# A change to a kernel

A Trainium2 kernel in raw Bass. Each change is traced through the code before it is run; then its result is given, and at the end why.

## The inputs

From the reference program:

~~~python
D_MODEL = 1024
BATCH = 1
SEQ = 512
DEPTH = 1
CHUNK = 64
Q_BLOCK = 128
ROPE_THETA = 500000.0
EPS = 1e-6
NEG = -1e30
MLA_HEADS = 8
MLA_Q_LORA = 384
MLA_KV_LORA = 256
MLA_NOPE = 64
MLA_ROPE = 32
MLA_V = 64
DSA_HEADS = 8
DSA_HEAD_DIM = 64
DSA_ROT = DSA_HEAD_DIM // 4
IDX_HEADS = 8
IDX_DIM = 64
IDX_ROT = IDX_DIM // 4
DSA_TOPK_MAX = 256
N_GROUPS = 8
EXPERTS_PER_GROUP = 4
N_EXPERTS = N_GROUPS * EXPERTS_PER_GROUP
EXPERT_FF = 256
TOPK_IN_GROUP = 2
IN_SIZES = (
    MLA_Q_LORA,
    MLA_KV_LORA,
    MLA_ROPE,
    DSA_HEADS * DSA_HEAD_DIM,
    DSA_HEADS * DSA_HEAD_DIM,
    DSA_HEADS * DSA_HEAD_DIM,
    IDX_HEADS * IDX_DIM,
    IDX_DIM,
    IDX_HEADS,
    D_MODEL,
    D_MODEL,
)
IN_WIDTH = sum(IN_SIZES)
N_META = 16
CONV_WIDTH = D_MODEL
CONV_KERNEL = 31
RWKV_HEAD = 64
RWKV_HEADS = D_MODEL // RWKV_HEAD
RWKV_WIDTH = RWKV_HEADS * RWKV_HEAD
DECAY_LORA = 64
ICLR_LORA = 64
GATE_LORA = 160
D_FF = 2816
FFN_KERNEL = 3
ALPHA = (2.0 * DEPTH) ** 0.25
def setup_inputs(seed=0):
    out = dict(first_inputs(seed))
    for name, value in second_inputs(seed + 1).items():
        if name != "x":
            out[name + "_2"] = value
    return out
def setup_inputs(seed=0):
    import zlib
    import numpy as np
    out = dict(_drawn_inputs(seed))
    spreads = {}
    factors = {'mla_q_norm_g': 2.944, 'b_router_group': 2.857, 'b_router_expert': 3.609}
    for name, (base, spread) in spreads.items():
        noise = np.random.default_rng([zlib.crc32(name.encode()), seed]).standard_normal(out[name].shape)
        drawn = base * np.exp(spread * noise) if base else spread * noise
        out[name] = __import__('jax').numpy.asarray(drawn.astype(out[name].dtype))
    for name, factor in factors.items():
        out[name] = (out[name] * factor).astype(out[name].dtype)
    return out
~~~

## The kernel

This version passes the check below. Parts that the changes do not touch are left out, as marked.

~~~python
import itertools
from contextlib import ExitStack
import numpy as np
import concourse.bass as bass
from concourse import mybir
F32 = mybir.dt.float32
F32R = mybir.dt.float32r
ALU = mybir.AluOpType
ACT = mybir.ActivationFunctionType
AX = mybir.AxisListType.X
P = 128
D = 1024
KD = D // P
T1 = 512
META = 16
T2 = T1 + META
T3 = T1 + 4
O3 = T2 - T3
# ... lines 19 to 23 left out
HEADS = 8
NOPE, ROPE_D = 64, 32
HD = 64
# ... lines 27 to 30 left out
D_FF = 2816
NF = D_FF // P
ALPHA = 2.0 ** 0.25
RH = 16
CH = 64
# ... lines 36 to 43 left out
SLAB0, _n = {}, 0
for _name, _c in SLAB_COUNTS:
    SLAB0[_name] = _n
# ... lines 47 to 78 left out
EPS_RMS, EPS_LN, EPS_GN = 0, 1, 2
# ... lines 80 to 129 left out
    kt, nt = -(-k // P), -(-n // width)
# ... lines 131 to 167 left out
    up = blocks(a["ffn_up_2"][0])
# ... lines 169 to 204 left out
def halves(t):
    return [(0, t)] if t <= 512 else [(0, t // 2), (t // 2, t)]
def fold(ap, t):
    return ap.rearrange("p (h w) -> p h w", h=len(halves(t)))
def program(nc, x_t, slabs, moe_slabs, params_d, router_bias, const0, const1, const2, meta_rows, final_row, out):
    top = ExitStack()
    with top:
        count = [0]
        first_sems = []
        def sem(name, first=None):
            count[0] += 1
            if first is None:
                return top.enter_context(nc.semaphore(name))
            first_sems.append(nc.alloc_semaphore(name=name))
            return first_sems[-1]
        def sbt(ctx, name, shape, dt=F32):
            return ctx.enter_context(nc.sbuf_tensor(name, shape, dt))
# ... lines 222 to 228 left out
        acc = [top.enter_context(nc.psum_tensor(f"acc{j}", [P, 2, 512], F32)) for j in range(4)]
# ... lines 230 to 235 left out
        def link(e, eng, ins):
            c = chains[e]
            c[1] += 1
            ins.then_inc(c[0], 1)
            eng.wait_ge(c[0], c[1])
        def k0(name, n=P, at=0):
            return c0[:, C0[name] + at:C0[name] + at + n]
        def pcol(name, k, rows=P):
            return par[0:rows, PCOL[name] + k:PCOL[name] + k + 1]
        def A(j, t, rows=P, r0=0):
            n = len(halves(t))
            return acc[j][r0:r0 + rows, 0:n, 0:t // n]
        issued, used = [0], [0]
        freed_by = {}
# ... lines 250 to 253 left out
        def load_slabs(sp, name=None):
# ... lines 255 to 259 left out
            for n in range(issued[0], stop):
                if n - RING in split_rank:
                    sp.wait_ge(lo_made, split_rank[n - RING] + 1)
                elif n >= RING:
                    sp.wait_ge(*freed_by[n - RING])
# ... lines 265 to 269 left out
        x_hi, x_lo, x_count = sem("x_hi_made"), sem("x_lo_made"), [0]
        x_scaled, x_full, fin_count = sem("x_scaled"), sem("x_full"), [0]
        split_rank = {}
        for name, cnt in SLAB_COUNTS:
            if name not in ("w_uq", "w_uk", "w_uv", "wa_up", "g_up"):
                for i in range(cnt):
                    split_rank[SLAB0[name] + i] = len(split_rank)
        in_split = list(split_rank)
        def slab_range(*names):
# ... lines 279 to 290 stand in the diff
            def act(self, act, n):
                if self.first is None:
                    self.first = self.next = n
                if n < self.next:
                    return
                self.next = n + 1
                slab_wait(act, n)
                before = split_rank[n] - self.depth
                if before >= split_rank[self.first]:
                    act.wait_ge(*freed_by[in_split[before]])
                nc.scalar.activation(self.hi[split_rank[n] % self.depth][:, :], ring[n % RING][:, :], ACT.Copy).then_inc(hi_made, 1)
            def pool(self, pool, n):
                if self.next_low is not None and n < self.next_low:
                    return
                self.next_low = n + 1
                pool.wait_ge(hi_made, split_rank[n] + 1)
                at = split_rank[n] % self.depth
                nc.gpsimd.tensor_tensor(self.lo[at][:, :], ring[n % RING][:, :], self.hi[at][:, :].bitcast(F32),
                                        ALU.subtract).then_inc(lo_made, 1)
            def begin(self, act, names, *operands):
                n = slab_range(*names)[0]
                self.act(act, n)
                x = operands[0]
                x.act(act, 0, x.kt // 2)
                self.act(act, n + 1)
                x.act(act, x.kt // 2, x.kt)
                for x in operands[1:]:
                    x.act(act)
# ... lines 319 to 325 left out
            def wait(self, pe, n):
                pe.wait_ge(lo_made, split_rank[n] + 1)
                return self.hi[split_rank[n] % self.depth], self.lo[split_rank[n] % self.depth]
        class Operand:
            def __init__(self, ctx, tag, kt, t, hi=None, lo=None):
                self.kt = kt
                self.hi, self.lo = (x if x is not None else sbt(ctx, f"{tag}_x{n}", [P, kt, t], F32R)
                                    for n, x in (("hi", hi), ("lo", lo)))
            def start(self, x, finish=None):
                self.x, self.base, self.finish = x, x_count[0], finish
                x_count[0] += self.kt
                if finish:
                    self.fin = fin_count[0]
                    fin_count[0] += self.kt
            def act(self, act, first=0, end=None):
                for k in range(first, end or self.kt):
                    if not self.finish:
                        nc.scalar.activation(self.hi[:, k, :], self.x(k), ACT.Copy).then_inc(x_hi, 1)
                        continue
                    scaling, func, gain, bias = self.finish
                    act.wait_ge(x_scaled, self.fin + k + 1)
                    if func is None:
                        nc.scalar.activation(self.hi[:, k, :], self.x(k), ACT.Copy).then_inc(x_hi, 1)
                        act.sem_inc(x_full, 1)
# ... lines 350 to 361 stand in the diff
                    if self.finish:
                        self.finish[0](k).then_inc(x_scaled, 1)
                        if k:
                            low(k - 1)
                    else:
                        low(k)
                if self.finish:
                    low(self.kt - 1)
            def wait(self, pe, k):
                pe.wait_ge(x_lo, self.base + k + 1)
        class Split:
            def __init__(self, hi, lo):
                self.hi, self.lo = hi, lo
            def wait(self, pe, k):
                pass
        class Tiles:
            def __init__(self, tiles):
                self.tiles = tiles
# ... lines 380 to 383 left out
        def tile_loop(act, w, stages, each, ahead=2, until=None):
            need = [t for name, kt, nt in stages for t in schedule(name, kt, nt)][:until]
            done = 0
            for i in range(len(need)):
                while done < min(i + ahead + 1, len(need)):
                    for n in need[done]:
                        w.act(act, n)
# ... lines 391 to 399 stand in the diff
                if isinstance(freed, list):
                    if first + i >= slots:
                        pe.wait_ge(freed[(first + i) % slots], (first + i) // slots)
                elif prior and i < slots:
                    pe.wait_ge(prior[0], prior[1] - slots + i + 1)
                elif first + i >= slots:
                    pe.wait_ge(freed, first + i - slots + 1)
                for k in range(kt):
# ... lines 408 to 410 left out
                    n, at = SLAB0[name] + b // 8, b % 8 * P
# ... lines 412 to 415 left out
                    else:
                        if b % 8 == 0:
                            hi, lo = w.wait(pe, n)
                        if i == 0:
                            x.wait(pe, k)
# ... lines 421 to 437 left out
        def normalize(tag, src, dst, kt, t, mean, gain, bias=None, eps=EPS_RMS, func=None, sent=None, left=None, enter=None, split=None):
            centre = bias is not None
            summed, centred, squared, sq_used, rooted, scaled = norm_sems
# ... lines 441 to 444 left out
            with ExitStack() as ctx:
# ... lines 446 to 448 left out
                with block() as b:
# ... lines 450 to 475 left out
                    def _(act):
# ... lines 477 to 491 left out
                        nc.scalar.activation(fold(std[:, :], t), A(1, t), ACT.Sqrt,
                                             bias=k0("eps", 1, eps)).then_inc(rooted, 1)
                        if split and enter:
                            split[0].act(act, split[0].ahead(split[1])[1])
                        if centre and not left:
                            for k in range(kt):
                                wait(act, scaled, k + 1)
                                ins = nc.scalar.activation(dst(k), dst(k), func or ACT.Identity, scale=gain(k),
                                                           bias=bias(k))
# ... lines 501 to 503 left out
                    def _(dve):
                        if centre:
                            wait(dve, summed, 1)
                            for k in range(kt):
                                nc.vector.tensor_tensor(fold(dst(k), t), fold(src(k), t), A(0, t),
                                                        ALU.subtract).then_inc(centred, 1)
                        wait(dve, rooted, 1)
# ... lines 511 to 513 left out
                        elif centre:
                            wait(dve, centred, kt)
                            wait(dve, squared, kt)
                            for k in range(kt):
                                nc.vector.tensor_tensor(dst(k), dst(k), rstd[:, :], ALU.mult).then_inc(scaled, 1)
                        else:
                            for k in range(kt):
                                nc.vector.scalar_tensor_tensor(out=dst(k), in0=src(k), scalar=gain(k),
                                                               in1=rstd[:, :], op0=ALU.mult, op1=ALU.mult)
                    if sent:
                        @b.sync
                        def _(sp):
                            done, stored, to = sent
                            for k in range(kt):
# ... lines 528 to 533 stand in the diff
        def first_block(first, xt):
            with ExitStack() as c1x:
                c1_at = -(-nc.sbuf_base // 32) * 32
                c1 = sbt(c1x, "c1", [P, N1])
                def k1(name, n=P, at=0):
                    return c1[:, C1[name] + at:C1[name] + at + n]
# ... lines 540 to 550 left out
                def arrived(eng, k):
                    if k == 0:
                        eng.wait_ge(c0_here, 16)
                    eng.wait_ge(x_here[k], 16)
                c1_here = sem("c1_here", True)
                with ExitStack() as mix:
# ... lines 557 to 559 left out
                    normalize("mix", lambda k: xt[:, k, :], lambda k: h[:, k, :], KD, T1, k0("mean1024"),
                              None, left=mix_rstd, enter=(load, arrived), split=(in_w, "c_q"))
# ... lines 562 to 571 left out
        def enter_second(x1, gain, xm, h, c2, turned, w, at):
# ... lines 573 to 575 left out
            added, gained, squared, centred, eased, rooted, normed = (sem("ent_" + n) for n in (
# ... lines 577 to 614 left out
                            mm = nc.tensor.transpose(bank(k)[:, t * P:(t + 1) * P], y[t][:, k * P:(k + 1) * P], k0("ident"))
# ... lines 616 to 677 left out
        def attention_part(att, mix, xt, h, k1, mix_rstd, c1_here, in_ctx, w, tables_at):
# ... lines 679 to 704 left out
            FIRST_ROPE, KR = 5, 10
# ... lines 706 to 885 left out
            up_ready, up_out, va_ready = sem("up_ready", True), sem("up_out", True), sem("va_ready", True)
# ... lines 887 to 949 left out
                        nc.tensor.matmul(acc[1][64:96, 1, :], k0("mean1024", 32), sq[k % 4][:, :], start=(k == 0),
                                         stop=(k == KD - 1)).then_inc(tallied, 1)
# ... lines 952 to 956 left out
                    pe_tiles(pe, w, "w_out", KD, KD, yx, T1, xo_ready, xo_out, then=behind, prior=(oy_out, 16))
# ... lines 958 to 979 left out
                    tile_loop(act, w, [("w_out", KD, 8)], take)
# ... lines 981 to 1076 left out
                    def low(p):
                        o = pairs[p][0][4]
                        dve.wait_ge(o_hi, p + 1)
                        nc.vector.tensor_tensor(to(p, o.lo), obank(p), to(p, o.hi).bitcast(F32), ALU.subtract).then_inc(o_lo, 1)
# ... lines 1081 to 1158 left out
                        mm = nc.tensor.transpose(by_token[:, tok, :], lgt[:, tok * P:(tok + 1) * P], k0("ident")[0:96, 0:96])
# ... lines 1160 to 1171 left out
                            nc.tensor.matmul(acc[3][:, 1, 8 * tok:8 * tok + 8], k1("before" if t == tok else "ones"),
                                             hot[:, t, :], start=(t == 0), stop=(t == tok))
# ... lines 1174 to 1271 left out
        def experts(mx, xt, x1, h, k1, for_seam):
# ... lines 1273 to 1277 left out
            AHEAD, RAW = MOE_AHEAD, MOE_RAW
# ... lines 1279 to 1343 left out
                            mm = nc.tensor.transpose(bank(5 + k // 4)[:, k % 4 * P:k % 4 * P + P], rows[:, k * P:(k + 1) * P], k0("ident"))
# ... lines 1345 to 1366 left out
                                mm = nc.tensor.transpose(bank(4)[:, f * P:(f + 1) * P], hid[e % 2][:, f * P:(f + 1) * P], k0("ident"))
# ... lines 1368 to 1542 left out
                    pool.sem_inc(y_free, 1)
                    fetch(0)
                    groups(pool, body)
        def second_block(pool_of_h, r_at, spare_at, h, c2, wa, enter):
# ... lines 1547 to 1554 stand in the diff
            here = lambda: -(-nc.sbuf_base // 32) * 32
            k_at = here()
            k = sbt(rx, "rw_k", [P, KD, T2])
            v_at = here()
            v = sbt(rx, "rw_v", [P, KD, T2])
            last_y = sem("last_y_stored")
            with ExitStack() as wx:
                with ExitStack() as cx:
                    cp = sbt(cx, "cp", [P, KD, TAPS - 1 + T2])
                    cv_at = here()
                    cv = sbt(cx, "cv", [P, KD, T2])
                    w = Weights(cx, "h", 3)
                    enter(w, k_at)
                    wc = wx.enter_context(nc.sbuf_tensor("rw_wc", [P, KD, 8], F32, side="right"))
                    a = wx.enter_context(nc.sbuf_tensor("rw_a", [P, KD, T2], F32, side="right"))
                    a_at = nc.sbuf_top
                    convolution_and_keys(cx, w, cp, cv, cv_at, v_at, a_at, wa, xg, h, r, k, v, a, wc, k2, last_y)
                recurrence(r, k, v, h, a, a, wc, k2, kk_r, last_y)
                with ExitStack() as mx:
# ... lines 1574 to 1580 stand in the diff
            count = dict(SLAB_COUNTS)
            at_tile = dict(zip(names, itertools.accumulate([0] + [count[n] for n in names])))
            MIX, KEY, VAL, GATE, OUT = (at_tile[n] for n in ("rw_r", "rw_k", "rw_v", "gate_a", "conv_out"))
            N_MIX = GATE - MIX
            mixed_in = ([r[:, i, :] for i in range(8)] + [k[:, i, :] for i in range(8)] + [v[:, i, :] for i in range(8)]
                        + [wa[:, :]] + [xg[:, i, :] for i in range(2)])
            ready, freed = sem("cv_ready"), [sem("cv_freed_even"), sem("cv_freed_odd")]
            slot = lambda i: A(i % 2, T2)
            free = lambda ins, i: ins.then_inc(freed[i % 2], 1)
            wait_free = lambda eng, i: eng.wait_ge(freed[i % 2], i // 2 + 1)
            wait_ready = lambda eng, i: eng.wait_ge(ready, i + 1)
# ... lines 1592 to 1594 left out
            s_made, summed, centred, squared, q_made, sq_summed, cv_rooted = (sem("cv_" + n) for n in (
# ... lines 1596 to 1598 left out
            tanhed, up_here, up_ready, up_read = sem("tanhed"), sem("wu_here"), sem("wu_ready"), sem("wu_read")
            ksq_made, ksq_used, rooted, bounded, inverted, owned = (sem("kk_" + n) for n in ("sq", "summed", "root", "bounded", "inverted", "owned"))
# ... lines 1601 to 1610 left out
            hi_at = -(-nc.sbuf_base // 32) * 32
            with ExitStack() as nx, block() as b:
                hx = Operand(nx, "h", KD, T2, lo=nc.alloc_sbuf_tensor_at("h_xlo", [P, KD, T2], F32R, offset=a_at))
                hx.start(lambda q: h[:, q, :])
                over = lambda n, i: nc.alloc_sbuf_tensor_at(n, [P, T2], F32, offset=hi_at + 4 * T2 * i)
# ... lines 1616 to 1619 left out
                late = sbt(nx, "late", [P, 3, T2])
# ... lines 1621 to 1921 left out
                    nc.gpsimd.tensor_copy(own[:, :, :], k0("ident")[0:16, 0:16].unsqueeze(2).to_broadcast([16, 16, 64])).then_inc(owned, 1)
# ... lines 1923 to 1960 left out
        def recurrence(r, k, v, kk, a, o, wc, k2, kk_r, last_y):
# ... lines 1962 to 1971 left out
            X_, M_, MT_, BACK = 0, 2, 4, 6
# ... lines 1973 to 2065 left out
            with ExitStack() as nx, block() as b:
# ... lines 2067 to 2090 left out
                JOINT = (X_, BACK)
                OUT = (BACK + 1, BACK)
                KEYED = (X_, M_)
# ... lines 2094 to 2101 left out
                    def items(ti):
                        for q in range(8):
                            for c, (c0_, cn) in enumerate(tiles[ti][2]):
                                yield q, c, c0_, cn
# ... lines 2106 to 2604 left out
        def group_norm_and_gate(xt, r, k, v, o, xg, k2, h, w):
# ... lines 2606 to 2609 left out
            with ExitStack() as nx, block() as b:
# ... lines 2611 to 2660 left out
                def _(act):
# ... lines 2662 to 2672 left out
                    for i in range(8):
                        act.wait_ge(scaled, i + 1)
                        nc.scalar.activation(o[:, i, O3:], o[:, i, O3:], ACT.Identity, scale=pcol("lnx_g", i),
                                             bias=pcol("lnx_b", i)).then_inc(shifted, 1)
                @b.vector
                def _(dve):
                    tt = nc.vector.tensor_tensor
# ... lines 2680 to 2687 left out
                    for i in range(8):
# ... lines 2689 to 2695 left out
                        tt(fold(v[:, i, O3:], T3), fold(v[:, i, O3:], T3), A(3, T3), ALU.mult).then_inc(bonus_read, 1)
                    dve.wait_ge(rooted, 1)
                    nc.vector.reciprocal(root[:, :], root[:, :]).then_inc(inverted, 1)
                    for i in range(8):
                        dve.wait_ge(spread, i + 1)
                        tt(fold(o[:, i, O3:], T3), fold(o[:, i, O3:], T3), A(i % 2, T3), ALU.mult).then_inc(scaled, 1)
# ... lines 2702 to 2706 left out
                def _(pool):
                    nc.gpsimd.tensor_copy(own[:, :, :], k0("ident")[0:16, 0:16].unsqueeze(2).to_broadcast([16, 16, 64])).then_inc(owned, 1)
                    w.pool(pool, w.ahead("gate_b")[0])
                    for i in range(8):
# ... lines 2711 to 2713 left out
                        nc.gpsimd.tensor_tensor(o[:, i, O3:], o[:, i, O3:], v[:, i, O3:], ALU.add).then_inc(added, 1)
                    pool.wait_ge(added, 8)
                @b.sync
                def _(sp):
                    h_back = sem("gn_h_back")
# ... lines 2719 to 2725 stand in the diff
            names = ["gate_b", "rw_out", "w_o2"]
            with ExitStack() as px, block() as b:
                hx, ox = Operand(px, "mg", KD, T3), Operand(px, "rwo", KD, T3)
                yx = Operand(px, "wo2", KD, T3, hi=hx.hi, lo=hx.lo)
                hx.start(lambda q: h[:, q, O3:])
# ... lines 2731 to 2736 stand in the diff
                    for name in names:
                        load_slabs(sp, name)
                    sp.wait_ge(back, 16)
                @b.tensor
# ... lines 2741 to 2747 stand in the diff
                    def take(i):
                        if i < 8:
                            act.wait_ge(g_ready, i + 1)
                            nc.scalar.activation(fold(gb[:, i, O3:], T3), A(i % 4, T3), ACT.Sigmoid,
                                                 bias=pcol("b_gate", 8 + i)).then_inc(g_out, 1)
                            ox.act(act, i, i + 1)
                        elif i < 16:
# ... lines 2755 to 2761 stand in the diff
                    ox.dve(dve)
                    for i in range(8):
                        dve.wait_ge(o_ready, i + 1)
                        dve.wait_ge(g_out, 8)
                        nc.vector.tensor_tensor(fold(gb[:, i, O3:], T3), fold(gb[:, i, O3:], T3), A(i % 4, T3),
                                                ALU.mult).then_inc(o_out, 1)
                        if i:
                            yx.low(dve, i - 1)
                    yx.low(dve, 7)
# ... lines 2771 to 2777 stand in the diff
                        w.pool(pool, n)
                    pool.wait_ge(back, 16)
                    for i in range(8):
                        pool.wait_ge(o_out, i + 1)
                        nc.gpsimd.tensor_tensor(y[:, i, O3:], y[:, i, O3:], gb[:, i, O3:], ALU.add).then_inc(y_done, 1)
# ... lines 2783 to 2826 stand in the diff
                            g = t[(2 * f + 1) % 4]
                            nc.scalar.activation(g[:, :], g[:, :], ACT.Silu).then_inc(silued, 1)
                        def round_hid(f):
                            act.wait_ge(hid_made, f + 1)
                            dx.act(act, f, f + 1)
                        def take(i):
                            act.wait_ge(up_ready, i + 1)
                            if i >= 4:
                                act.wait_ge(tapped, i - 3)
                            nc.scalar.activation(fold(up[i % 4][:, 2:2 + T3], T3), A(i % 4, T3), ACT.Copy).then_inc(up_read, 1)
# ... lines 2837 to 2842 left out
                        tile_loop(act, w, [("ffn_up", KD, 2 * NF)], take)
                        for f in range(EARLY, NF):
                            if f == NF - 4:
                                silu(NF - 1)
                                wd.act(act, down[2])
# ... lines 2848 to 2856 stand in the diff
                        for i in range(2 * NF):
                            f = i // 2 + NF * (i % 2)
                            tap = lambda j: par[:, o_w + 3 * f + j:o_w + 3 * f + j + 1]
                            d = t[i % 4][:, :]
                            dve.wait_ge(up_read, i + 1)
# ... lines 2862 to 2868 left out
                            if i % 2 and 0 <= i // 2 - 4 < EARLY:
                                dx.low(dve, i // 2 - 4)
                        for f in range(EARLY, NF):
                            dx.low(dve, f)
# ... lines 2873 to 2884 stand in the diff
                            if f >= NF - 2:
                                wd.pool(pool, down[f - NF + 2])
                            pool.wait_ge(silued, f + 1)
# ... lines 2888 to 2899 stand in the diff
                x1, gain, xm = first_block(first, xt)
                x2r_at = -(-nc.sbuf_base // 32) * 32
                x2r = sbt(second, "x2r", [P, 2, KD, T2])
                spare_at = [-(-nc.sbuf_base // 32) * 32]
# ... lines 2904 to 2906 left out
                wa = sbt(second, "wa", [P, T2])
                def enter(w, at):
# ... lines 2909 to 2924 left out
~~~

## The check

Each version is built for the chip and then run in the instruction-level simulator with its race detector on. The run must end, and the outputs must be finite and agree with the reference within bounds. A version can fail by a data race, a semaphore race, a deadlock, NaN or inf, wrong values, a read of memory that it has not written, or a refusal by the build. The simulator fills memory that was never written with NaN and refuses most reads of bytes that still belong to an earlier tile. The race detector takes semaphore waits and drains, with what follows from them, as order. Queue order serves between TensorE's matmuls and transposes, except in the row-tile case below; on another engine it does not order a compute instruction's write after an earlier compute instruction's read, whatever the distance. It also counts as data races, when nothing orders them, two engines on one PSUM bank and 32-partition quadrant, reads included; two matmuls from different row tiles of one tiling mode into one bank and quadrant; and two Pool instructions in which different Q7 cores both read or both write the same 16 partitions, the cores being counted from each operand's start partition. A wait on an engine's compute instruction covers its earlier compute instructions. Most reads of SBUF or PSUM bytes last written under another tensor's name are refused, padding included.

## Change 1, to the kernel above

~~~diff
--- before.py
+++ after.py
@@ -279,12 +279,13 @@
             table = dict(SLAB_COUNTS)
             return [SLAB0[m] + i for m in names for i in range(table[m])]
         class Weights:
-            def __init__(self, ctx, tag, depth=3, hi_at=None, side="left"):
+            def __init__(self, ctx, tag, depth=3, hi_at=None, side="left", lo_at=None):
                 self.depth = depth
                 own = lambda n: ctx.enter_context(nc.sbuf_tensor(f"{tag}_{n}", [P, 1024], F32R, side=side))
                 self.hi = [own(f"whi{i}") if hi_at is None else
                            nc.alloc_sbuf_tensor_at(f"{tag}_whi{i}", [P, 1024], F32R, offset=hi_at + 4096 * i) for i in range(depth)]
-                self.lo = [own(f"wlo{i}") for i in range(depth)]
+                self.lo = [own(f"wlo{i}") if lo_at is None else
+                           nc.alloc_sbuf_tensor_at(f"{tag}_wlo{i}", [P, 1024], F32R, offset=lo_at + 4096 * i) for i in range(depth)]
                 self.first = self.next_low = None
             def ahead(self, name):
                 return slab_range(name)[:2]
@@ -350,12 +351,12 @@
                     else:
                         nc.scalar.activation(self.hi[:, k, :], self.x(k), func, scale=gain(k), bias=bias(k)).then_inc(x_hi, 1)
                         nc.scalar.activation(self.x(k), self.x(k), func, scale=gain(k), bias=bias(k)).then_inc(x_full, 1)
-            def low(self, dve, k):
-                dve.wait_ge(x_hi, self.base + k + 1)
+            def low(self, eng, k, tensor_tensor=None):
+                eng.wait_ge(x_hi, self.base + k + 1)
                 if self.finish:
-                    dve.wait_ge(x_full, self.fin + k + 1)
-                nc.vector.tensor_tensor(self.lo[:, k, :], self.x(k), self.hi[:, k, :].bitcast(F32),
-                                        ALU.subtract).then_inc(x_lo, 1)
+                    eng.wait_ge(x_full, self.fin + k + 1)
+                (tensor_tensor or nc.vector.tensor_tensor)(self.lo[:, k, :], self.x(k), self.hi[:, k, :].bitcast(F32),
+                                                           ALU.subtract).then_inc(x_lo, 1)
             def dve(self, dve):
                 low = lambda k: self.low(dve, k)
                 for k in range(self.kt):
@@ -391,9 +392,22 @@
                     done += 1
                 if each:
                     each(i)
-        def pe_tiles(pe, w, name, kt, nt, x, t, ready, freed, rows=P, first=0, slots=4, then=None, ahead=None, mid=None, prior=None):
+        def pe_tiles(pe, w, name, kt, nt, x, t, ready, freed, rows=P, first=0, slots=4, then=None, ahead=None, mid=None, prior=None, lead=0):
             n_blocks = nt * kt
-            for i in range(nt):
+            if lead:
+                assert kt == 8 and lead <= w.depth and not first
+                sets = [w.wait(pe, SLAB0[name] + i) for i in range(lead)]
+                for k in range(kt):
+                    x.wait(pe, k)
+                    for i, (hi, lo) in enumerate(sets):
+                        for s, (t0, t1) in enumerate(halves(t)):
+                            for m, (wp, xp) in enumerate([(hi, x.hi), (hi, x.lo), (lo, x.hi)]):
+                                mm = nc.tensor.matmul(acc[i][0:rows, s, 0:t1 - t0], wp[:, k * P:k * P + rows], xp[:, k, t0:t1],
+                                                      start=(k == 0 and m == 0), stop=(k == kt - 1 and m == 2))
+                        if k == kt - 1:
+                            mm.then_inc(ready, 1)
+                            freed_by[SLAB0[name] + i] = (ready, i + 1)
+            for i in range(lead, nt):
                 j = (first + i) % slots
                 if ahead:
                     ahead(first + i)
@@ -528,6 +542,134 @@
                                 sp.wait_ge(done, k + 1)
                                 sp.dma_start(to[:, k, :], dst(k)).then_inc(stored, 16)
                             sp.wait_ge(stored, 16 * kt)
+        RUNNING = {"summed": 1, "guessed": 1, "centred": 8, "squared": 8, "s_done": 1, "q_used": 7, "totalled": 2, "noted": 1,
+                   "mean_diag": 1, "mean_out": 1, "var_made": 1, "rooted": 1, "rstd_diag": 1, "rstd_out": 1, "met": 8}
+        running = {}
+        rounds = [0]
+        class RunningNorm:
+            def __init__(self, tag, ctx, x, t, eps, tiles):
+                self.x, self.t, self.eps = x, t, eps
+                self.S, self.Q, self.sq, self.diag = tiles[0], tiles[1], tiles[2:6], tiles[6:8]
+                self.per = -(-(t // len(halves(t))) // P)
+                self.W = t // len(halves(t)) // self.per
+                self.n = self.per * len(halves(t))
+                self.small = [sbt(ctx, f"{tag}_small{i}", [P, self.n]) for i in range(6)]
+                if not running:
+                    running.update((name, sem("run_" + name)) for name in RUNNING)
+                self.base = {name: n * rounds[0] for name, n in RUNNING.items()}
+                rounds[0] += 1
+            def wait(self, eng, name, n):
+                eng.wait_ge(running[name], self.base[name] + n)
+            def off(self, c):
+                return c // self.per, c % self.per * self.W
+            def chunk(self, c):
+                return slice(c * self.W, (c + 1) * self.W)
+            def pe_guess(self, pe):
+                self.wait(pe, "summed", 1)
+                for s, (lo, hi) in enumerate(halves(self.t)):
+                    mm = nc.tensor.matmul(acc[3][:, s, 0:hi - lo], k0("mean1024"), self.S[:, lo:hi], start=True, stop=True)
+                mm.then_inc(running["guessed"], 1)
+            def pe_total(self, bank, left, first):
+                for c in range(self.n):
+                    mm = nc.tensor.matmul(acc[0][0:self.W, bank, c:c + 1], left[:, self.chunk(c)], k0("mean1024", 1),
+                                          start=first and c == 0, stop=not first and c == self.n - 1)
+                return mm
+            def pe_spread(self, j, diag):
+                for c in range(self.n):
+                    s, at = self.off(c)
+                    mm = nc.tensor.matmul(acc[j][:, s, at:at + self.W], k0("mean1024")[0:self.W, :],
+                                          diag[0:self.W, self.chunk(c)], start=True, stop=True)
+                return mm
+            def pe_end(self, pe):
+                self.wait(pe, "s_done", 1)
+                self.pe_total(0, self.S, True)
+                self.wait(pe, "q_used", 7)
+                self.pe_total(1, self.Q, True)
+                self.wait(pe, "centred", 8)
+                self.pe_total(0, self.x(7), False).then_inc(running["totalled"], 1)
+                self.wait(pe, "squared", 8)
+                self.pe_total(1, self.sq[3], False).then_inc(running["totalled"], 1)
+                self.wait(pe, "mean_diag", 1)
+                self.pe_spread(3, self.diag[0]).then_inc(running["mean_out"], 1)
+                self.wait(pe, "rstd_diag", 1)
+                self.pe_spread(2, self.diag[1]).then_inc(running["rstd_out"], 1)
+            def dve_tile(self, dve, i, evicted):
+                tt, stt = nc.vector.tensor_tensor, nc.vector.scalar_tensor_tensor
+                x, t, S, Q, sq = self.x, self.t, self.S, self.Q, self.sq
+                def centre(k):
+                    stt(out=fold(x(k), t), in0=A(3, t), scalar=-4.0, in1=fold(x(k), t), op0=ALU.mult,
+                        op1=ALU.add).then_inc(running["centred"], 1)
+                def add(k):
+                    self.wait(dve, "centred", k + 1)
+                    link("dve", dve, tt(S, S, x(k), ALU.add))
+                if i == 1:
+                    dve.wait_ge(evicted, 2)
+                    tt(S, x(0), x(1), ALU.add).then_inc(running["summed"], 1)
+                if i == 3:
+                    dve.wait_ge(evicted, 4)
+                    self.wait(dve, "summed", 1)
+                    self.wait(dve, "guessed", 1)
+                    for k in range(4):
+                        centre(k)
+                    link("dve", dve, stt(out=fold(S, t), in0=A(3, t), scalar=-8.0, in1=fold(S, t), op0=ALU.mult, op1=ALU.add))
+                    add(2)
+                    add(3)
+                if i >= 4:
+                    dve.wait_ge(evicted, i + 1)
+                    centre(i)
+                if i == 4:
+                    add(4)
+                    self.wait(dve, "squared", 2)
+                    tt(Q, sq[0], sq[1], ALU.add).then_inc(running["q_used"], 2)
+                for k in {4: (2, 3), 5: (4,), 6: (5, 6)}.get(i, ()):
+                    if k == 4:
+                        add(5)
+                    if k == 5:
+                        self.wait(dve, "centred", 7)
+                        tt(S, S, x(6), ALU.add).then_inc(running["s_done"], 1)
+                    self.wait(dve, "squared", k + 1)
+                    self.wait(dve, "q_used", k)
+                    tt(Q, Q, sq[k % 4], ALU.add).then_inc(running["q_used"], 1)
+            def dve_end(self, dve):
+                tt, ts, W, n = nc.vector.tensor_tensor, nc.vector.tensor_scalar, self.W, self.n
+                mean, mm, var, std, rstd = (x[0:W, 0:n] for x in self.small[0:5])
+                def diagonal(to, col):
+                    for c in range(n):
+                        ins = ts(to[0:W, self.chunk(c)], k0("ident")[0:W, 0:W], col[:, c:c + 1], float(D), ALU.mult, ALU.mult)
+                    return ins
+                self.wait(dve, "totalled", 1)
+                nc.vector.tensor_copy(mean, acc[0][0:W, 0, 0:n]).then_inc(running["noted"], 1)
+                self.wait(dve, "noted", 1)
+                link("dve", dve, tt(mm, mean, mean, ALU.mult))
+                diagonal(self.diag[0], mean).then_inc(running["mean_diag"], 1)
+                self.wait(dve, "totalled", 2)
+                tt(var, acc[0][0:W, 1, 0:n], mm, ALU.subtract).then_inc(running["var_made"], 1)
+                self.wait(dve, "rooted", 1)
+                link("dve", dve, nc.vector.reciprocal(rstd, std))
+                diagonal(self.diag[1], rstd).then_inc(running["rstd_diag"], 1)
+                for k in range(2):
+                    self.dve_mean(dve, k)
+            def dve_mean(self, dve, k):
+                self.wait(dve, "mean_out", 1)
+                nc.vector.tensor_tensor(fold(self.x(k), self.t), fold(self.x(k), self.t), A(3, self.t),
+                                        ALU.subtract).then_inc(running["met"], 1)
+            def dve_scale(self, dve, k):
+                self.wait(dve, "rstd_out", 1)
+                self.wait(dve, "met", k + 1)
+                return nc.vector.tensor_tensor(fold(self.x(k), self.t), fold(self.x(k), self.t), A(2, self.t), ALU.mult)
+            def act_table(self, act):
+                nc.scalar.activation(self.small[5][:, 0:1], k0("eps", 1, self.eps), ACT.Sqrt)
+            def act_tile(self, act, i):
+                for k in range(4) if i == 3 else range(i, i + 1) if i > 3 else ():
+                    self.wait(act, "centred", k + 1)
+                    if k >= 4:
+                        self.wait(act, "q_used", k - 3)
+                    nc.scalar.activation(self.sq[k % 4], self.x(k), ACT.Square).then_inc(running["squared"], 1)
+            def act_end(self, act):
+                W, n = self.W, self.n
+                self.wait(act, "var_made", 1)
+                nc.scalar.activation(self.small[3][0:W, 0:n], self.small[2][0:W, 0:n], ACT.Sqrt,
+                                     bias=k0("eps", 1, self.eps)[0:W, :]).then_inc(running["rooted"], 1)
         loaded, h_turned = sem("inputs_loaded"), sem("h_turned")
         gain_in, meta_in = sem("ent_gain_in"), sem("ent_meta_in")
         v_back = [sem("v_back_first"), sem("v_back_rest")]
@@ -1547,8 +1689,8 @@
             def k2(name, n=CH, at=0):
                 return c2[:, C2[name] + at:C2[name] + at + n]
             with ExitStack() as rx:
-                mixers(rx, pool_of_h, h, k2, wa, enter)
-            ffn(h, r_at, spare_at)
+                ln1, fw, fw_at = mixers(rx, pool_of_h, h, k2, wa, enter)
+            ffn(h, r_at, spare_at, ln1, fw, fw_at)
         def mixers(rx, pool_of_h, h, k2, wa, enter):
             xg = sbt(rx, "xg", [P, 2, T2])
             kk_r, r = pool_of_h[:, :, :, :].rearrange("p s k t -> p s (k t)"), pool_of_h[:, 1, :, :]
@@ -1574,7 +1716,11 @@
                     w = Weights(mx, "mg")
                     with ExitStack() as gx:
                         group_norm_and_gate(sbt(gx, "gn_scratch", [P, KD, T1]), r, k, v, a, xg, k2, h, w)
-                    merge(h, r, k, a, w)
+                    assert v_at % 32 == 0 and v_at - k_at == 4 * KD * T2
+                    fw_at = v_at - 8192
+                    fw = Weights(None, "ff", 3, fw_at, lo_at=fw_at + 12288)
+                    ln1 = merge(h, r, k, a, w, fw)
+            return ln1, fw, fw_at
         def convolution_and_keys(cx, w, cp, cv, cv_at, v_at, a_at, wa, xg, h, r, k, v, a, wc, k2, last_y):
             kk = h
             names = ["conv_in", "rw_r", "rw_k", "rw_v", "rw_wa", "rw_g", "gate_a", "conv_out"]
@@ -2719,7 +2865,7 @@
                     sp.dma_start(h[:, :, :], h_d).then_inc(h_back, 16)
                     load_slabs(sp, "g_up")
                     sp.wait_ge(h_back, 16)
-        def merge(h, y, gb, o, w):
+        def merge(h, y, gb, o, w, fw):
             back = sem("unspilled")
             g_ready, g_out, o_ready, o_out, y_done = (sem("mg_" + n) for n in ("g_ready", "g_out", "o_ready", "o_out", "y_done"))
             w_ready, w_out = sem("mg_w_ready"), sem("mg_w_out")
@@ -2731,6 +2877,8 @@
                 ox.start(lambda q: o[:, q, O3:])
                 yx.start(lambda q: y[:, q, O3:])
                 parts = slab_range(*names)
+                ln = RunningNorm("ln1", px, lambda q: h[:, q, O3:], T3, EPS_LN, [o[:, q, O3:] for q in range(8)])
+                to_ffn = slab_range("ffn_up")[:3]
                 @b.sync
                 def _(sp):
                     sp.dma_start(y[:, :, :], y_d).then_inc(back, 16)
@@ -2741,7 +2889,9 @@
                 def _(pe):
                     pe_tiles(pe, w, "gate_b", KD, 8, hx, T3, g_ready, g_out)
                     pe_tiles(pe, w, "rw_out", KD, 8, ox, T3, o_ready, o_out, prior=(g_out, 8))
-                    pe_tiles(pe, w, "w_o2", KD, 8, yx, T3, w_ready, w_out, prior=(o_out, 8))
+                    pe_tiles(pe, w, "w_o2", KD, 8, yx, T3, w_ready, w_out, slots=3, prior=(o_out, 8),
+                             then=lambda i: ln.pe_guess(pe) if i == 2 else None)
+                    ln.pe_end(pe)
                 @b.scalar
                 def _(act):
                     w.begin(act, ["gate_b"], hx)
@@ -2755,7 +2905,14 @@
                             act.wait_ge(y_done, i - 7)
                             act.wait_ge(g_ready, 8)
                             yx.act(act, i - 8, i - 7)
+                        else:
+                            if i == 16:
+                                ln.act_table(act)
+                            for n in {22: to_ffn[:1], 23: to_ffn[1:]}.get(i, ()):
+                                fw.act(act, n)
+                            ln.act_tile(act, i - 16)
                     tile_loop(act, w, [(name, KD, 8) for name in names], take)
+                    ln.act_end(act)
                 @b.vector
                 def _(dve):
                     hx.dve(dve)
@@ -2771,7 +2928,9 @@
                     for i in range(8):
                         dve.wait_ge(w_ready, i + 1)
                         nc.vector.scalar_tensor_tensor(out=fold(h[:, i, O3:], T3), in0=fold(h[:, i, O3:], T3), scalar=ALPHA,
-                                                       in1=A(i % 4, T3), op0=ALU.mult, op1=ALU.add).then_inc(w_out, 1)
+                                                       in1=A(i % 3, T3), op0=ALU.mult, op1=ALU.add).then_inc(w_out, 1)
+                        ln.dve_tile(dve, i, w_out)
+                    ln.dve_end(dve)
                 @b.gpsimd
                 def _(pool):
                     for n in parts[:11]:
@@ -2783,44 +2942,55 @@
                         w.pool(pool, parts[11 + i])
                     for n in parts[19:]:
                         w.pool(pool, n)
-        def ffn(h, free_at, spare_at):
+                    for n in to_ffn:
+                        fw.pool(pool, n)
+            return ln
+        def ffn(h, free_at, spare_at, ln1, w, w_at):
             up_ready, up_read, tapped, silued, hid_made = (sem("ff_" + n) for n in ("up_ready", "up_read", "tapped", "silued", "hid"))
             dn_ready, dn_out, stored = sem("ff_dn_ready"), sem("ff_dn_out"), sem("out_stored")
             with ExitStack() as fx:
+                low_at = -(-nc.sbuf_base // 32) * 32
+                low = sbt(fx, "ff_low", [P, (w_at + 24576 - low_at) // 4])
+                assert low_at < w_at and nc.sbuf_base >= w_at + 24576
                 hid = sbt(fx, "ff_hid", [P, NF, T3])
                 ht = lambda q: h[:, q, O3:]
-                ln1_rstd = sbt(fx, "ln1_rstd", [P, T3])
                 wd = Weights(fx, "fd", 2, free_at)
                 EARLY = 8
-                spare = [free_at + 2 * 4096 + 4 * T1 * i for i in range(4)] + spare_at
+                spare = [free_at + 2 * 4096 + 4 * T1 * i for i in range(4)] + spare_at + [
+                    low_at + 4 * T1 * i for i in range((w_at - low_at) // (4 * T1))]
                 early = [(f"fd_x{n}{f}", f + (n == "lo") * EARLY) for n in ("hi", "lo") for f in range(EARLY)]
                 early = [nc.alloc_sbuf_tensor_at(name, [P, T1], F32R, offset=spare[i]) if i < len(spare) else sbt(fx, name, [P, T1], F32R)
                          for name, i in early]
                 fd_hi, fd_lo = early[:EARLY], early[EARLY:]
                 up_at = -(-nc.sbuf_base // 32) * 32
-                w = Weights(fx, "ff")
-                normalize("ln1", ht, ht, KD, T3, k0("mean1024"), None, True, EPS_LN, left=ln1_rstd, split=(w, "ffn_up"))
                 with ExitStack() as ux, block() as b:
                     hx = Operand(ux, "ff", KD, T3)
-                    assert nc.sbuf_base >= up_at + 4 * T1 * 2 * (NF - EARLY)
+                    late = [w_at + 4 * T1 * i for i in range(12)] + [up_at + 4 * T1 * i for i in range(16)]
+                    assert len(late) == 2 * (NF - EARLY) and nc.sbuf_base >= late[-1] + 4 * T1
                     up = [sbt(ux, f"ff_up{i}", [P, 2 + T3]) for i in range(4)]
                     t = [sbt(ux, f"ff_t{i}", [P, T3]) for i in range(4)]
-                    over = lambda name, i: nc.alloc_sbuf_tensor_at(name, [P, T1], F32R, offset=up_at + 4 * T1 * i)
+                    over = lambda name, i: nc.alloc_sbuf_tensor_at(name, [P, T1], F32R, offset=late[i])
                     fd_hi += [over(f"fd_xhi{f}", f - EARLY) for f in range(EARLY, NF)]
                     fd_lo += [over(f"fd_xlo{f}", f + NF - 2 * EARLY) for f in range(EARLY, NF)]
                     padded = sem("ff_padded")
-                    hx.start(ht, (lambda q: nc.vector.tensor_tensor(ht(q), ht(q), ln1_rstd[:, :], ALU.mult),
-                                  ACT.Identity, lambda q: pcol("ln1_g", q), lambda q: pcol("ln1_b", q)))
+                    hx.start(ht, (None, ACT.Identity, lambda q: pcol("ln1_g", q), lambda q: pcol("ln1_b", q)))
+                    on = lambda q: h[:, q, META:]
+                    ln2 = RunningNorm("ln2", ux, on, T1, EPS_LN, [x[:, 0:T1] for x in up + t])
+                    mean2, mean2_here, out_made = sbt(ux, "ln2_mean", [P, T1]), sem("ff_mean_here"), sem("out_made")
+                    scaled2, off2, mean_again = sem("ff_scaled"), sem("ff_mean_off"), sem("ff_mean_again")
                     dx = Operand(ux, "fd", NF, T1, hi=Tiles(fd_hi), lo=Tiles(fd_lo))
                     dx.start(lambda f: hid[:, f, T3 - T1:])
                     down = slab_range("ffn_down")
                     @b.tensor
                     def _(pe):
-                        pe_tiles(pe, w, "ffn_up", KD, 2 * NF, hx, T3, up_ready, up_read)
-                        pe_tiles(pe, wd, "ffn_down", NF, 8, dx, T1, dn_ready, dn_out, prior=(up_read, 2 * NF))
+                        pe_tiles(pe, w, "ffn_up", KD, 2 * NF, hx, T3, up_ready, up_read, lead=2)
+                        pe_tiles(pe, wd, "ffn_down", NF, 8, dx, T1, dn_ready, dn_out, slots=3, prior=(up_read, 2 * NF),
+                                 then=lambda i: ln2.pe_guess(pe) if i == 2 else None)
+                        ln2.pe_end(pe)
+                        ln2.pe_spread(1, ln2.diag[0]).then_inc(mean_again, 1)
                     @b.scalar
                     def _(act):
-                        w.begin(act, ["ffn_up"], hx)
+                        hx.act(act)
                         act.wait_ge(padded, 4)
                         def silu(f):
                             act.wait_ge(tapped, 2 * f + 2)
@@ -2848,9 +3018,22 @@
                             round_hid(f)
                         for n in down[3:]:
                             wd.act(act, n)
+                        ln2.act_table(act)
+                        for i in range(8):
+                            ln2.act_tile(act, i)
+                        ln2.act_end(act)
+                        act.wait_ge(mean_again, 1)
+                        nc.scalar.activation(mean2[:, :], acc[1][:, 0, :], ACT.Copy).then_inc(mean2_here, 1)
+                        for k in range(8):
+                            act.wait_ge(scaled2, k + 1)
+                            nc.scalar.activation(on(k), on(k), ACT.Identity, scale=pcol("ln2_g", k),
+                                                 bias=pcol("ln2_b", k)).then_inc(out_made, 1)
                     @b.vector
                     def _(dve):
-                        hx.dve(dve)
+                        for k in range(8):
+                            ln1.dve_scale(dve, k).then_inc(x_scaled, 1)
+                            if k + 2 < 8:
+                                ln1.dve_mean(dve, k + 2)
                         o_w = PCOL["ffn_dw"]
                         for i in range(4):
                             nc.vector.memset(up[i][:, 0:2], 0.0).then_inc(padded, 1)
@@ -2873,12 +3056,23 @@
                         for i in range(8):
                             dve.wait_ge(dn_ready, i + 1)
                             nc.vector.scalar_tensor_tensor(out=h[:, i, META:], in0=h[:, i, META:], scalar=ALPHA,
-                                                           in1=acc[i % 4][:, 0, :], op0=ALU.mult, op1=ALU.add).then_inc(dn_out, 1)
+                                                           in1=acc[i % 3][:, 0, :], op0=ALU.mult, op1=ALU.add).then_inc(dn_out, 1)
+                            ln2.dve_tile(dve, i, dn_out)
+                        ln2.dve_end(dve)
+                        for k in range(8):
+                            if k >= 5:
+                                dve.wait_ge(off2, k - 4)
+                                nc.vector.tensor_tensor(on(k), on(k), acc[2][:, 0, :], ALU.mult).then_inc(scaled2, 1)
+                                continue
+                            ln2.dve_scale(dve, k).then_inc(scaled2, 1)
+                            if 2 <= k + 2 < 5:
+                                ln2.dve_mean(dve, k + 2)
                     @b.gpsimd
                     def _(pool):
                         parts = slab_range("ffn_up")
-                        for n in parts[:4]:
-                            w.pool(pool, n)
+                        for k in range(KD):
+                            hx.low(pool, k, nc.gpsimd.tensor_tensor)
+                        w.pool(pool, parts[3])
                         for f in range(NF):
                             for n in parts[2 * f + 4:2 * f + 6]:
                                 w.pool(pool, n)
@@ -2888,12 +3082,16 @@
                             nc.gpsimd.tensor_tensor(hid[:, f, :], t[2 * f % 4][:, :], t[(2 * f + 1) % 4][:, :],
                                                     ALU.mult).then_inc(hid_made, 1)
                         wd.all_pool(pool, ["ffn_down"])
+                        pool.wait_ge(mean2_here, 1)
+                        for k in range(5, 8):
+                            nc.gpsimd.tensor_tensor(on(k), on(k), mean2[:, :], ALU.subtract).then_inc(off2, 1)
                     @b.sync
                     def _(sp):
                         load_slabs(sp, "ffn_down")
-            ht = lambda q: h[:, q, META:]
-            normalize("ln2", ht, ht, KD, T1, k0("mean1024"), lambda q: pcol("ln2_g", q), lambda q: pcol("ln2_b", q), EPS_LN,
-                      sent=(sem("out_made"), stored, out))
+                        for k in range(8):
+                            sp.wait_ge(out_made, k + 1)
+                            sp.dma_start(out[:, k, :], on(k)).then_inc(stored, 16)
+                        sp.wait_ge(stored, 16 * 8)
         with ExitStack() as second:
             with ExitStack() as first:
                 xt = first.enter_context(nc.sbuf_tensor("xt", [P, KD, T1], F32, side="right"))
~~~

### Trace

1. The hunks in order.
- `Weights`: `lo_at` places `lo` at a fixed offset.
- `Operand.low`: engine selectable.
- `pe_tiles`: `lead` runs the first tiles k-major into `acc[i]`.
- `RunningNorm`: new; `acc[0]`, `acc[2]`, `acc[3]`, fifteen `run_*` semaphores, tiles S, Q, sq, diag, small.
- `mixers`: `fw` at `v_at - 8192`, 24576 bytes.
- `merge`: `ln` over `o[:, q, O3:]`; `w_o2` on 3 slots; `fw.act`, `fw.pool` for three slabs.
- `ffn`: `low` filler, `late` offsets, `ln2` over `up + t`, `mean2`, Pool lows, `ffn_down` on 3 slots, both `normalize` calls removed, stores moved in.

2. Shapes. T3 = 516: two halves of 258, `per` = 3, W = 86, n = 6. T1 = 512: one half, `per` = 4, W = 128, n = 4. Chunk c of S covers columns 86c to 86c+86, and `off(c)` gives bank c//3, offset (c%3)·86; these agree.

3. Counts per round. `centred`: 4 at i = 3, then one each for i = 4..7, total 8. `q_used`: 2 at i = 4, then k = 2, 3, 4, 5, 6, total 7. `met`: round one 2 + 6 = 8; round two 2 + 3 = 5, and no round follows. All bases match `RUNNING`.

4. Can the waits form a cycle? In `merge`, PE tile 3 waits `w_out` ≥ 1; `pe_guess` after tile 2 waits `summed`, raised by DVE at i = 1 after `w_out` ≥ 2. Neither needs a later PE tile. ACT `take(19)` runs after `w.act` up to tile 21, whose slot needs `freed_by` of tile 18, while `centred` needs tile 19, whose slab is already copied. At i = 6, DVE waits `squared` ≥ 7; ACT's square 6 waits `centred` ≥ 7 and `q_used` ≥ 3, both raised earlier. No cycle in the printed lines. In `ffn`, ACT finishes all `wd.act` first; those wait only on PE tiles, and PE tile i waits `dn_out` ≥ i−2. Tile 7 needs `dn_out` ≥ 5, the DVE eviction at i = 4, which precedes `self.wait(dve, "squared", 2)` in the same trip. At i = 3 DVE waits on `guessed` only. The last slab frees that ACT needs come from tiles at or below 7, so ACT reaches the squares.

5. Is `acc[3]` free for `pe_guess`? In `merge`, `rw_out` tile 7 wrote `acc[3]`, read by DVE with `o_out` = 8. With `slots=3`, tile 2 waits `prior[1] - 3 + 2 + 1` = 8. Tile 0 waits `o_out` ≥ 6 for `acc[0]`, last read at count 5. In `ffn`, tile 2 waits `up_read` ≥ 44, covering tile 43 in `acc[3]`. Closed by those prior waits.

6. Is `o` free for S, Q, sq? ACT reads `o[:, i]` in `ox.act`, DVE in `ox.dve`, whose `low` waits `x_hi`. DVE later waits `w_ready`, which follows PE waits on `x_lo` for `ox`. The write of S is ordered through that chain, and the squares follow `centred`.

7. `pe_end` and bank 0 and 1 of `acc[0]`. Tile 6 used `acc[0]`, evicted at `w_out` = 7; DVE waits `evicted` ≥ 7 before `centre(6)`, and `s_done` follows. `pe_total(0, S, True)` is therefore ordered. Flags: `start` only at c = 0, disjoint columns, later columns overwrite on cleared bits, the second pass accumulates. The Trainium skill, PSUM — Partial Sum Buffer, gives this as a working idiom. DVE copies bank 0 after `totalled` ≥ 1 while PE may write bank 1; the banks differ. `var` reads bank 1 after `totalled` ≥ 2.

8. `pe_spread(3)` waits `mean_diag`, after DVE's wait on `totalled`, after PE's wait on `centred` = 8, so all reads of the guess are over. `pe_spread(2)`: `acc[2]` was evicted at tile 5. `pe_spread(1, ln2.diag[0])`: tile 7 in `acc[1]` was evicted before `centre(7)`. ACT alone reads `acc[1]` after `mean_again`, while DVE reads `acc[2]` and `acc[3]`.

9. Arithmetic. The guess is S/1024 summed over 256 features, a quarter of their mean; times −4 gives g. S = x0 + x1 needs −2g = −8·A3, as written. S then adds centred x2..x6, and PE adds x7. The diagonal times `float(D)` cancels `mean1024`. The values are consistent.

10. DVE neighbours. `centre(0)` rewrites x0 read by the `summed` add; `self.wait(dve, "summed", 1)` orders it. `add(5)` runs at i = 5 after `centred` ≥ 6 and is linked. `Q` updates wait `q_used` ≥ k. ACT overwrites `sq[0]` for k = 4 after `q_used` ≥ 1; the increment is `then_inc(..., 2)`, one step from base to base + 2, so a single increment meets the wait. `dve_mean(0)` writes x0, read by ACT's square 0, ordered through `squared` ≥ 2. x7 is read by PE before `mean_out`. `rstd` is linked before `diagonal`.

11. Across the block into `ffn`: `ln1.dve_scale` reads `A(2)`, `dve_mean` reads `A(3)`, while PE's lead writes `acc[0]`, `acc[1]`. Tile 2 into `acc[2]` has no slot wait since i < 4, but the lead passed `x.wait(pe, 7)`: `x_lo` from Pool follows `x_hi`, which follows `x_scaled` = 8, covering earlier DVE reads. Closed.

12. `fw` placement. It covers the last 8192 bytes of `k` (16896 bytes; from byte 8704, inside tile 4 at 8448) and 16384 bytes of `v`. In `merge`, `k` is `gb`: Pool reads `gb[:, 7]` with `y_done` = 8, and ACT waits `y_done` ≥ 8 at i = 15, before `fw.act` at i = 22. Pool's `fw.pool` follows `hi_made`. In `ffn`, `low` reserves the range and PE reads under the `ff_whi` names that wrote it.

13. `late` buffers over `fw` and `hx`: written by `round_hid` for f ≥ 8 after `tile_loop`, whose last `take` waits `up_ready` = 44; DVE lows follow `x_hi`. Pool's reads of `hi` precede `lo_made`, which PE waited on. The old version laid 28 tiles from `up_at`; now 16·2048 = 32768 ≤ 33024 bytes of `hx`.

14. `x_lo` now has Pool increments for `hx` and DVE increments for `dx`. Could a `dx.low` increment meet an `hx` wait? The first `dx.low` follows `up_read`, which follows `up_ready` ≥ 1, issued after `x.wait(pe, 7)`. The order is fixed. `hi_made` and `lo_made` ranks stay in sequence: three slabs in `merge`, `parts[3]` next; `w.act` skips n below `next`.

15. `ln2` over `up` and `t`. S = `up[0]` is written at DVE i = 1, after `dn_ready`, which follows all 22 `dx` lows and hence every `hid_made` and tap. ACT's square into `t[1]` follows `centred`. Pool's subtract on `on(5..7)` waits `mean2_here`, later than all squares and PE's read of x7. DVE waits `off2`; `rstd_out` was passed at k = 0.

16. `fw.act` calls `slab_wait` inside `merge`, whose SP loop loads only `names`. Whether `load_slabs` runs ahead into `ffn_up`, and how far given `lo_made` waits, is in lines left out; the ring slot frees come from Pool's earlier `w.pool` calls. The SBUF total and the semaphore count cannot be formed; `ffn` drops 24576 bytes of own weights and adds about 2 KiB. The Trainium skill does not say whether a one-column fp32 matmul is refused.

17. Weighing. No printed line gives a fault on any schedule. The riskiest new access is PE's tile 2 of `ffn_up` overwriting `acc[2]` under `ln1.dve_scale`, closed by `x.wait(pe, k)` in the lead loop. Residual risk lies in the unseen slab loading, space, and the new matmul shapes. The forecast is a pass.

Verdict before the run: it passes the check (chance of passing: 62 in 100).

### Result

The version passed the check. It also gave the right result on a Trainium2 chip.

## Why change 1 passed

A near version failed with a data race:

~~~text
PsumBankConflict: PSUM bank conflict (core 0): Activation READ(acc3) and the earlier DVE READ(acc3) both use PSUM bank 6, partitions 0-31, and nothing orders them: the earlier instruction is DVE instruction #1976 and engine Activation is only synchronized with DVE instructions through #1969.
Prior Instruction I-20471 : DVE TensorTensor wait:S[run_mean_out]>=2 out=[dt.float32@x2r_set+544:[[8448, 128], [1, 512]]] in=[dt.float32@x2r_set+544:[[8448, 128], [1, 512]], dt.float32@acc3_set:[[1024, 128], [1, 512]]] op=AluOpType.subtract  update:S[run_met]++1
[cut]
~~~

From that version to this one:

~~~diff
--- before.py
+++ after.py
@@ -2978,5 +2978,5 @@
                     ln2 = RunningNorm("ln2", ux, on, T1, EPS_LN, [x[:, 0:T1] for x in up + t])
                     mean2, mean2_here, out_made = sbt(ux, "ln2_mean", [P, T1]), sem("ff_mean_here"), sem("out_made")
-                    scaled2, off2 = sem("ff_scaled"), sem("ff_mean_off")
+                    scaled2, off2, mean_again = sem("ff_scaled"), sem("ff_mean_off"), sem("ff_mean_again")
                     dx = Operand(ux, "fd", NF, T1, hi=Tiles(fd_hi), lo=Tiles(fd_lo))
                     dx.start(lambda f: hid[:, f, T3 - T1:])
@@ -2988,4 +2988,5 @@
                                  then=lambda i: ln2.pe_guess(pe) if i == 2 else None)
                         ln2.pe_end(pe)
+                        ln2.pe_spread(1, ln2.diag[0]).then_inc(mean_again, 1)
                     @b.scalar
                     def _(act):
@@ -3022,6 +3023,6 @@
                             ln2.act_tile(act, i)
                         ln2.act_end(act)
-                        ln2.wait(act, "mean_out", 1)
-                        nc.scalar.activation(mean2[:, :], acc[3][:, 0, :], ACT.Copy).then_inc(mean2_here, 1)
+                        act.wait_ge(mean_again, 1)
+                        nc.scalar.activation(mean2[:, :], acc[1][:, 0, :], ACT.Copy).then_inc(mean2_here, 1)
                         for k in range(8):
                             act.wait_ge(scaled2, k + 1)
~~~

The tightest place is the end of `ln2`, where three engines need the mean. DVE takes it from PSUM in `dve_mean`, which reads `A(3, self.t)`. Pool has no PSUM access, so ACT copies the mean into `mean2` for it.

The near version copied from `acc[3][:, 0, :]` after `ln2.wait(act, "mean_out", 1)`. DVE waits on the same value, `run_mean_out` ≥ 2 in the second round, so both reads were released by one matmul, and no wait ordered this pair. The message names it: the ACT read and DVE subtract I-20471, both on bank 6.

The deciding rule is in the message and in the Trainium skill, PSUM — Partial Sum Buffer: two engines on one bank and quadrant collide even when both only read, raising an error and returning wrong data.

This version writes the mean a second time with `ln2.pe_spread(1, ln2.diag[0]).then_inc(mean_again, 1)`, and ACT reads `acc[1][:, 0, :]` after `act.wait_ge(mean_again, 1)`. `acc[1]` is free by then: tile 7 (7 % 3 = 1) was evicted before `centre(7)`, and PE passed `self.wait(pe, "centred", 8)`. DVE then touches only `acc[2]` and `acc[3]`.

The trace in hindsight. Step 8 decided it: ACT alone reads `acc[1]` after `mean_again` while DVE reads `acc[2]` and `acc[3]`. Step 17 ranked another access as riskiest.

Step 4 is false in "At i = 3 DVE waits on `guessed` only": that trip also waits on `dn_ready` ≥ 4, `evicted` ≥ 4, `summed` and, in `add`, `centred`. None of these comes from ACT, so the finding of no cycle stands. Step 4 is also false in saying that the `wd.act` calls "wait only on PE tiles": each first calls `slab_wait(act, n)`. Step 9 slips a sign: A3 times −4 gives −g, not g, as its own −2g = −8·A3 shows. Step 16 miscounts the space: the 24576 bytes of weights are not saved, since `low` holds `w_at + 24576 - low_at` bytes per partition, more than 24576 because `low_at < w_at`.

Steps 4 and 16 rested on left-out lines (the slab frees in `pe_tiles`, `load_slabs`). The result settles the doubts of step 16: slab run-ahead, SBUF space, semaphore count and the one-column fp32 matmul all built and ran.

To carry over. When a change adds a second engine that reads a matmul result out of PSUM, check that its bank and quadrant differ from those the first reader uses, or that a wait orders the two reads; a shared wait on the producing matmul does not order them.
